# A change to a kernel

A Trainium2 kernel in raw Bass. Each change is traced through the code before it is run; then its result is given, and at the end why.

## The inputs

From the reference program:

~~~python
D_MODEL = 1024
BATCH = 1
SEQ = 1024
DEPTH = 1
MLA_HEADS = 8
MLA_Q_LORA = 256
MLA_KV_LORA = 128
MLA_NOPE_DIM = 64
MLA_ROPE_DIM = 32
MLA_V_DIM = 64
ROPE_THETA = 10000.0
Q_BLOCK = 128
SC_DIM = 256
SC_WIDTH = 3
SSD_HEADS = 4
SSD_HEAD_DIM = 64
SSD_GROUPS = 2
SSD_STATE = 128
SSD_CONV_WIDTH = 4
SSD_CHUNK = 128
FFN_DIM = 2816
FFN_CONV_WIDTH = 3
NORM_EPS = 1e-6
MLA_QK_DIM = MLA_NOPE_DIM + MLA_ROPE_DIM
MLA_OUT = MLA_HEADS * MLA_V_DIM
SSD_DIM = SSD_HEADS * SSD_HEAD_DIM
SSD_CONV_DIM = SSD_DIM + 2 * SSD_GROUPS * SSD_STATE
SSD_IN = SSD_DIM + SSD_CONV_DIM + SSD_HEADS
IN_WIDTHS = (MLA_Q_LORA, MLA_KV_LORA, MLA_ROPE_DIM, SC_DIM, SC_DIM, SC_DIM, SSD_IN)
IN_SPLITS = tuple(int(v) for v in np.cumsum(IN_WIDTHS)[:-1])
D_IN = sum(IN_WIDTHS)
D_MIX = MLA_OUT + SC_DIM + SSD_DIM
N_HEADS_A = 4
HEAD_DIM_A = 64
W_A = N_HEADS_A * 2 * HEAD_DIM_A
N_HEADS_B = 4
HEAD_DIM_B = D_MODEL // 8
W_B = N_HEADS_B * HEAD_DIM_B
CONV_W = 4
MLSTM_CHUNK = 64
EPS = 1e-6
def setup_inputs(seed=0):
    out = dict(first_inputs(seed))
    for name, value in second_inputs(seed + 1).items():
        if name != "x":
            out[name + "_2"] = value
    return out
def setup_inputs(seed=0):
    import zlib
    import numpy as np
    out = dict(_drawn_inputs(seed))
    spreads = {}
    factors = {'norm_ffn_pre': 2.82,
     'norm_ffn_post': 11.037,
     'mla_q_norm': 8.0,
     'mla_kv_norm': 8.0,
     'ssd_conv_b': 7.781,
     'ssd_dt_bias': 22.368,
     'ssd_norm': 30.112,
     'norm_a_2': 111.666,
     'norm_b_2': 96.828,
     'ssd_a_log': 8.0,
     'ffn_conv_b': 4.972,
     'norm_post_2': 13.955}
    for name, (base, spread) in spreads.items():
        noise = np.random.default_rng([zlib.crc32(name.encode()), seed]).standard_normal(out[name].shape)
        drawn = base * np.exp(spread * noise) if base else spread * noise
        out[name] = __import__('jax').numpy.asarray(drawn.astype(out[name].dtype))
    for name, factor in factors.items():
        out[name] = (out[name] * factor).astype(out[name].dtype)
    return out
~~~

## The kernel

This version passes the check below. Parts that the changes do not touch are left out, as marked.

~~~python
from contextlib import ExitStack, contextmanager
import numpy as np
import concourse.bass as bass
from concourse import mybir
ALU = mybir.AluOpType
ACT = mybir.ActivationFunctionType
AX = mybir.AxisListType
F32 = mybir.dt.float32
F32R = mybir.dt.float32r
BF16 = mybir.dt.bfloat16
I32 = mybir.dt.int32
P = 128
S = 1024
D = 1024
KT = D // P
TT = S // P
HALF = 512
MLA_HEADS, QK_DIM, NOPE, ROPE = 8, 96, 64, 32
FFN = 2816
FT = FFN // P
SSD_HEADS = 4
DIFF_HEADS = 4
ML_HEADS = 4
EPS = 1e-6
LAM_INIT = 0.8 - 0.6 * float(np.exp(-0.3 * 0))
ML_UNITS = 6
MLA_GROUPS = 2 + 2 * TT
STAGE_UNITS = [("in", 18), ("mla", 4), ("out", 2 * KT), ("ffn_first", 8),
               ("ffn", 6 * (FT // 2 - 2)), ("ffn_tail", 4), ("ffn_last", 8),
               ("diff_first", 8), ("diff", 1 + 4 * (DIFF_HEADS - 1)), ("mlstm", 5 + ML_UNITS * (ML_HEADS - 1)),
               ("merge", 3 * KT), ("out2", 2 * KT)]
# ... lines 32 to 38 stand in the diff
    for name, n in stages:
        out[name] = at
        at += n
    return out, at
UNIT0, UNITS = starts(STAGE_UNITS)
assert UNITS % 2 == 0
GROUP0, GROUPS = starts(STAGE_GROUPS)
DIFF_HALVES, ML_HALVES = 12, 14
STAGE_HALVES = [("diff", DIFF_HALVES * (DIFF_HEADS - 1) + 10), ("mlstm_first", 8),
                ("mlstm", ML_HALVES * (ML_HEADS - 1) + 6)]
HALF0, _ = starts(STAGE_HALVES)
NORMS = [("mix_pre", 1), ("q", 2), ("kv", 1), ("ssd", 2)]
POST_SQUARES = [("mix_post", 2 * KT), ("ffn_post", 2 * KT)]
SQUARE0, _ = starts(POST_SQUARES)
NORM_TILES0, _ = starts(NORMS)
NORM_INDEX = {name: i for i, (name, _) in enumerate(NORMS)}
SPLITS = [("mix_pre", 8), ("kv", 1), ("q", 2), ("mix", 2 * KT), ("y", 8),
          ("merged", 8)]
SPLIT0, _ = starts(SPLITS)
VECTORS = [("norm_mix_pre", 8), ("norm_mix_post", 8), ("norm_ffn_pre", 8), ("norm_ffn_post", 8),
           ("norm_pre_2", 8), ("mla_q_norm", 2), ("mla_kv_norm", 1),
           ("ssd_norm", 2), ("sc_conv", 2 * 3), ("ssd_conv", 6 * 5), ("dt_bias", 1), ("a_log", 1),
           ("ssd_d", 2), ("ffn_conv", FT * 2 * 4), ("gate_bias", 1), ("ml_conv", ML_HEADS * 2 * 4),
           ("norm_a", 4), ("norm_b", 4), ("inv_freq", 1), ("phase", 1), ("turn", 1), ("sign", 1),
           ("eps", 1), ("low_rows", 1)]
VEC0, NVEC = starts(VECTORS)
CONVOLVED = [0, 2, 4, 1, 3, 5]
OUT2_ORDER = [0, 1, 7, 2, 3, 4, 5, 6]
SQUARES = ["ident", "ones", "below", "rope_sum", "ahead"]
def program(nc, wts, x_in, pos, vec_in, sq_in, aug_in, lam_in, gain_in, y_out):
    spill = nc.dram_tensor("x_spill", (P, KT * S), F32).ap()
    with ExitStack() as ctx:
# ... lines 71 to 75 left out
        def sem(name):
            return ctx.enter_context(nc.semaphore(name))
        X = at("X", 0, [P, KT, S])
        RAW = at("RAW", 32, [P, KT, S])
# ... lines 80 to 84 left out
        SQ = at("SQ", 152, [P, 2, S])
# ... lines 86 to 144 left out
        DVT0 = SQ[:, 0, :]
        DV = at("DV", 20, [P, TT, P])
# ... lines 147 to 151 left out
        GR = at("GR", 156, [P, S], F32R)
        GROWS = [RAW[0:8, n, :] for n in (0, 1, 2, 3, 6, 7)]
        GHIGH = RAW[0:8, 1, :].bitcast(F32R)
# ... lines 155 to 161 left out
        MVT, MV = DVT, DV
# ... lines 163 to 181 left out
        PG = ctx.enter_context(nc.psum_tensor("PG", [P, 2, S], F32))
        PT = ctx.enter_context(nc.psum_tensor("PT", [P, 2, HALF], F32))
        PO = ctx.enter_context(nc.psum_tensor("PO", [P, 2, HALF], F32))
        POf = PO[:, :, :].rearrange("p a n -> p (a n)")
        PTf = PT[:, :, :].rearrange("p a n -> p (a n)")
# ... lines 187 to 191 left out
        g_ready = sem("g_ready")
        g_free = [sem("g_free0"), sem("g_free1")]
        dve_step = sem("dve_step")
# ... lines 195 to 206 left out
            "c_sq", "c_sum1", "c_root1", "c_x", "c_x2", "c_x2u", "c_root2", "c_n", "c_hi", "c_lo"))
        p_ready, p_free = sem("p_ready"), [sem("p_free0"), sem("p_free1")]
        in_act, ssd_scored = sem("in_act"), sem("ssd_scored")
        xbc_ready = sem("xbc_ready")
        rows_act, rows_dve = sem("rows_act"), sem("rows_dve")
        pos_in, tab_r, tab_sin = sem("pos_in"), sem("tab_r"), sem("tab_sin")
        tab_done = sem("tab_done")
        ssd_rows, sel_set = sem("ssd_rows"), sem("sel_set")
        dd_ready, e_ready = sem("dd_ready"), sem("e_ready")
        pp_ready, pv_used, ssd_x = sem("pp_ready"), sem("pv_used"), sem("ssd_x")
        ssd_acc, ssd_y = sem("ssd_acc"), sem("ssd_y")
        bt_turned, bt_kept, left_set, left_exp = (sem(n) for n in (
            "bt_turned", "bt_kept", "left_set", "left_exp"))
        xs_ready, state_sum, state_kept, cf_exp, cf_ready = (sem(n) for n in (
            "xs_ready", "state_sum", "state_kept", "cf_exp", "cf_ready"))
        krot_t, krot_kept, krot_done = sem("krot_t"), sem("krot_kept"), sem("krot_done")
        m_neg, m_exp, m_prob = sem("m_neg"), sem("m_exp"), sem("m_prob")
        t_ready = sem("t_ready")
        t_free = sem("t_free")
        pv_half, att_free = sem("pv_half"), sem("att_free")
        f_act, f_silu, f_prod, f_hi, f_lo = (sem(n) for n in (
            "f_act", "f_silu", "f_prod", "f_hi", "f_lo"))
        spilled, aug_set, aug_k, lam_loaded, lam_prod, lam_exp, lam_ready = (sem(n) for n in (
            "spilled", "aug_set", "aug_k", "lam_loaded", "lam_prod", "lam_exp", "lam_ready"))
        d_q, d_k, d_v, d_vop = (sem(n) for n in ("d_q", "d_k", "d_v", "d_vop"))
        d_scores, d_neg, d_exp, d_prob, d_tready, d_tfree, d_half = (sem(n) for n in (
            "d_scores", "d_neg", "d_exp", "d_prob", "d_tready", "d_tfree", "d_half"))
        hb_ready = sem("hb_ready")
        hb_free = [sem("hb_free0"), sem("hb_free1")]
# ... lines 236 to 241 stand in the diff
            "m_conv", "m_taps", "m_q", "m_v", "m_o", "m_vop", "m_scores"))
        m_rows = sem("m_rows")
        m_mn, m_me, m_dd, m_e, m_pp, m_used, m_abs, m_h, m_sq, m_root, m_y, m_den = (
            sem(n) for n in ("m_mn", "m_me", "m_dd", "m_e", "m_pp", "m_used", "m_abs",
                             "m_h", "m_sq", "m_root", "m_y", "m_den"))
        m_wide = sem("m_wide")
        g_sig, g_done = sem("g_sig"), sem("g_done")
        x_back, gain_in_place = sem("x_back"), sem("gain_in_place")
        o_ready, o_square, o_root, o_scaled, o_done = (sem(n) for n in (
            "o_ready", "o_square", "o_root", "o_scaled", "o_done"))
        xt_turned, xt_kept = sem("xt_turned"), sem("xt_kept")
        y_stored = sem("y_stored")
        PRIMED = {"pool": [m_rows],
                  "pe": [pv_half, d_half, m_used],
                  "act": [att_free, d_o, d_exp],
                  "dve": [hb_free[0], hb_free[1], sq_sum, m_h, m_y, d_y, m_pp, g_done, d_prob, m_prob]}
        def primed(eng, semaphore, value):
            eng.wait_ge(semaphore, value + 1)
        def v(name, k=0):
            return vec[:, VEC0[name] + k:VEC0[name] + k + 1]
        class Groups:
            done = g_ready
            def __init__(self, stage, i=0, stride=0, first=0):
                self.base, self.i, self.stride = GROUP0[stage] + first, i, stride
                assert stride % 2 == 0
            def slot(self, k):
                return (self.base + k) % 2
            def psum(self, k):
                return PG[:, self.slot(k), :]
            def before(self, pe, k):
                n = (self.base + k) // 2
                if n or not isinstance(self.i, int):
                    pe.wait_ge(g_free[self.slot(k)], self.i * (self.stride // 2) + n)
            def ready(self, eng, k):
                eng.wait_ge(g_ready, self.i * self.stride + (self.base + k + 1))
            def free(self, k):
                return g_free[self.slot(k)]
            def wait_free(self, eng, k):
                eng.wait_ge(g_free[self.slot(k)],
                            self.i * (self.stride // 2) + ((self.base + k) // 2 + 1))
# ... lines 282 to 296 left out
        class Wide:
# ... lines 298 to 301 left out
            def psum(self, k):
                return (PTf, POf)[k % 2]
            def before(self, pe, k):
                pe.wait_ge(p_free[k % 2], self.i * (self.stride // 2) + (self.base + k) // 2)
            def ready(self, eng, k):
                eng.wait_ge(p_ready, self.i * self.stride + (self.base + k + 1))
            def free(self, k):
                return p_free[k % 2]
            def wait_free(self, eng, k):
                eng.wait_ge(p_free[k % 2], self.i * (self.stride // 2) + ((self.base + k) // 2 + 1))
        DOWN = 8
        def down_bank(wide, g, k):
            def bank(m):
                return (wide, 2 * (m // 4) + m % 2) if m % 4 < 2 else (g, k + 2 * (m // 4) + m % 2)
            return bank
        def down_banks(i, behind=0):
            return down_bank(Wide(FFN_WIDE + 2 - 4 * behind, i, 4), Groups("ffn", i, 8, first=-8 * behind), 2)
        FFN_WIDE = 8
        DIFF_WIDE = FFN_WIDE + 2 + 4 * (FFN_PAIRS - 2)
        IN_DT, IN_Q, IN_KV, IN_Z, IN_SC = 0, 1, 3, 7, 12
        IN_XBC = (4, 5, 6, 9, 10, 11)
        def mixer_bank(j):
            return (j + 1) % 2 if j < 4 else j % 2
        def last_bank(n):
            return PG[:, Groups("ffn_last").slot(n), halves(n // 2)]
        def last_free(pe, n):
            g = Groups("ffn_last")
            if n < 4:
                g.before(pe, n % 2)
            else:
                g.wait_free(pe, n - 4)
        def token_bank(t):
            return (PTf, POf, PG[:, 0, :], PG[:, 1, :])[t % 4]
        def chain_rs(j):
            return (PO[:, 0, :], PT[:, 1, :])[j % 2]
        def chain_t(j, k):
            return PG[:, k % 2, halves(1)] if j % 2 else PT[:, k % 2, :]
        def chain_tn(j, k):
            if j % 2 == 0:
                return PT[:, k % 2, :]
            return T[:, 1, halves(1)] if k % 2 else PO[:, 1, :]
        def half_square(m):
            return PT[:, m % 2, :] if m < KT else T[:, 1, halves(m)]
        def unit_slot(stage, k):
            return (UNIT0[stage] + k) % 2
        NDONE = {"q": 2, "kv": 3, "ssd": 5}
        def diff_scores(t, c):
            at = c * HALF if t < 4 else 0
            return PG[:, 0, at:at + (t + 1) * P]
        def diff_neg(t, c):
            return t + 1 if t < 4 else 4 + 2 * (t - 4) + c + 1
        def mla_group(i, t, hh):
            return MLA_GROUPS * i + 2 + 2 * t + hh
        def mla_bank(t, hh, q):
            return 2 * t + hh if t < 4 else 8 + 4 * (t - 4) + 2 * hh + q
        def chunk(j):
            return slice(j * P, (j // 4 + 1) * HALF)
        def weighted(j, hh):
            return PP[:, hh, j % 2, (j % 4) * P:]
        def halves(m):
            return slice((m % 2) * HALF, (m % 2 + 1) * HALF)
        class Halves:
            def __init__(self, stage, i=0, stride=0):
                self.base, self.i, self.stride = HALF0[stage], i, stride
                assert stride % 2 == 0 and self.base % 2 == 0
            def bank(self, m):
                return PG[:, 1, halves(m)]
            def free(self, m):
                return hb_free[m % 2]
            def before(self, pe, m):
                primed(pe, hb_free[m % 2], self.i * (self.stride // 2) + (self.base + m) // 2)
            def ready(self, eng, m):
                eng.wait_ge(hb_ready, self.i * self.stride + (self.base + m + 1))
# ... lines 375 to 400 left out
        def _(pool):
            for semaphore in PRIMED["pool"]:
                pool.sem_inc(semaphore, 1)
            pool.memset(zero[:, :], 0.0).then_inc(zero_set, 1)
            pool.wait_ge(zero_set, 1)
            def split_part(i, n, q, reused=True):
# ... lines 407 to 414 left out
                pool.tensor_tensor(WL[:, slot, part], WR[:, slot, part], WH[:, slot, part].bitcast(F32),
                                   ALU.subtract).then_inc(w_split, 1)
# ... lines 417 to 474 left out
            def split_out2(n):
                u, raw, place = UNIT0["out2"] + n, WR[:, n % 2, :], UNIT0["out2"] + n - 1
                pool.wait_ge(w_loaded[n % 2], 16 * (u // 2) + 16)
                for q in range(2):
# ... lines 479 to 487 left out
                    pool.tensor_tensor(lo, raw[:, part], hi.bitcast(F32), ALU.subtract).then_inc(w_split, 1)
# ... lines 489 to 492 left out
        def _(pe):
            for semaphore in PRIMED["pe"]:
                pe.sem_inc(semaphore, 1)
# ... lines 496 to 516 left out
            def projection(stage, g, k, u, hi, lo, i=0, stride=0, between=lambda: None):
                slot = unit(stage, u, i, stride)
                g.before(pe, k)
                product(g.psum(k), [(slot, b, hi[:, b, :], lo[:, b, :]) for b in range(KT)],
                        w_used[1], (1, KT // 2), lambda: unit(stage, u, i, stride, 1), between).then_inc(g_ready, 1)
            def first_pair(stage, g, k, name, hi=HH, lo=HL):
                for b in range(KT):
                    pe.wait_ge(s_lo, SPLIT0[name] + b + 1)
                    w = slice(b * P, (b + 1) * P)
                    for n in range(2):
                        slot = unit(stage, n, q=b // (KT // 2))
                        if b == 0:
                            g.before(pe, k + n)
# ... lines 530 to 542 left out
                        if b == KT - 1:
                            m.then_inc(g_ready, 1)
# ... lines 545 to 603 left out
            def turn_tiles(g, src):
                for t in range(TT):
                    g.before(pe, t)
# ... lines 607 to 609 left out
                    m.then_inc(g_ready, 1)
            def wait_split(name):
                pe.wait_ge(s_lo, SPLIT0[name] + dict(SPLITS)[name])
            def turn(out, src, first=None):
                for t in range(TT):
                    m = pe.transpose(out[:, t * P:(t + 1) * P], src[:, t * P:(t + 1) * P], ident)
                    if first is not None and t == 0:
                        m.then_inc(first, 1)
                return m
            pe.wait_ge(consts_ready, 1)
            g = Groups("x")
            for t in range(TT):
                pe.wait_ge(x_loaded[t], 16)
                g.before(pe, t)
                turn(g.psum(t), RAW[:, t, :]).then_inc(g_ready, 1)
            norm("mix_pre")
            def mixer_rows(grp, hh, wide, k):
                pe.wait_ge(sel_set, 2 * grp + hh + 1)
                wide.before(pe, k)
# ... lines 629 to 632 left out
            def mixer_tokens(grp, wide, k):
                pe.wait_ge(xbc_ready, (1, 4)[grp])
                wide.before(pe, k)
                turn(wide.psum(k), XBC[:, grp, :]).then_inc(p_ready, 1)
# ... lines 637 to 642 left out
            def rope_rows(wide, k):
                wide.before(pe, k)
# ... lines 645 to 719 left out
            def beside(half):
# ... lines 721 to 725 left out
                elif half == 9:
                    pe.wait_ge(ssd_rows, 1)
                    turn(Wide(0).psum(0), DR).then_inc(p_ready, 1)
# ... lines 729 to 765 left out
            def keys(p, k):
                g.before(pe, k)
                product(g.psum(k), [(slot, p, KNH[:, 0, :], KNL[:, 0, :])],
                        w_used[1] if p == 0 else w_used[0] if p == 3 else None).then_inc(g_ready, 1)
            def token_values(p, k):
                g.before(pe, k)
# ... lines 772 to 776 left out
                m.then_inc(g_ready, 1)
# ... lines 778 to 783 left out
            def queries(i, hh):
                slot = unit("mla", 1 + i // 2, q=i % 2)
                k = MLA_GROUPS * i + hh
                g.before(pe, k)
                product(g.psum(k), [(slot, 4 * (i % 2) + 2 * hh + b, QNH[:, b, :], QNL[:, b, :])
                                    for b in range(2)],
                        None if hh else w_used[1 - i % 2]).then_inc(g_ready, 1)
# ... lines 791 to 793 left out
            for i in range(MLA_HEADS // 2):
                def scores(t, hh):
                    n = mla_group(i, t, hh)
                    g.before(pe, n)
# ... lines 798 to 803 left out
                    pe.matmul(g.psum(n)[:, t * P:(t + 1) * P], identb[:, :], aheadb[:, :],
                              start=False, stop=True).then_inc(g_ready, 1)
# ... lines 806 to 847 left out
            g.before(pe, 0)
            g.before(pe, 1)
            for m in half_pair("out", 0, [g.psum(n)[:, halves(0)] for n in range(2)], 0,
                               lambda b: pe.wait_ge(s_lo, SPLIT0["mix"] + b + 1)):
                m.then_inc(g_ready, 1)
            for n in range(2, KT):
                g.before(pe, n)
                half_unit("out", n, g.psum(n)[:, halves(0)], 0).then_inc(g_ready, 1)
            for n in range(KT):
                g.before(pe, KT + n)
                half_unit("out", KT + n, g.psum(KT + n)[:, halves(1)], 1,
                          (lambda b: pe.wait_ge(s_lo, SPLIT0["mix"] + KT + b + 1)) if n == 0 else lambda b: None,
                          {0: lambda: chain_sum(0), 3: lambda: chain_sums(0, 4, KT)}.get(n, lambda: None))\
                    .then_inc(g_ready, 1)
                if n == 2:
                    chain_sums(0, 0, 4)
            def prologue(stage, g, wide, j, early, middle, late):
                outs = [g.psum(0), g.psum(1), PTf, POf]
                for n in range(2):
                    g.before(pe, n)
                half_pair(stage, 0, [outs[n][:, halves(0)] for n in range(2)], 0,
                          lambda b: pe.wait_ge(c_lo, KT * j + (b + 1)), early)
                for n in (2, 3):
                    wide.before(pe, n - 2)
                    half_unit(stage, n, outs[n][:, halves(0)], 0, mid=middle if n == 2 else lambda: None)
                late()
                for m in half_pair(stage, 4, [outs[n][:, halves(1)] for n in range(2)], 1,
                                   lambda b: pe.wait_ge(c_lo, KT * (j + 1) + (b + 1))):
                    m.then_inc(g_ready, 1)
# ... lines 877 to 881 left out
            def down(banks, u, pair, i=0, stride=0):
                pe.wait_ge(f_lo, 2 * pair + 2)
                for m in range(DOWN):
# ... lines 885 to 887 left out
                    bank.before(pe, k)
# ... lines 889 to 892 left out
            def down_part(h, m, x):
                n = KT * h + m
                slot = unit("ffn_last", 4 * h + m // 2, q=m % 2)
# ... lines 896 to 908 left out
                if x == 1:
                    ins.then_inc(g_ready, 1)
            def last_downs():
                pe.wait_ge(f_lo, 2 * (FFN_PAIRS - 1))
                for m in range(4):
                    down_part(0, m, 0)
                pe.wait_ge(f_lo, 2 * FFN_PAIRS)
                for m in range(4):
                    down_part(0, m, 1)
                for m in range(4, KT):
                    for x in range(2):
                        down_part(0, m, x)
                for m in range(KT):
                    for x in range(2):
                        down_part(1, m, x)
                    if m == 0:
                        chain_sum(2)
                    if m in (3, 4):
                        chain_sums(2, 2 * m - 6, 2 * m - 4)
                    if m == 5:
                        chain_sums(2, 4, KT)
            prologue("ffn_first", Groups("ffn_first"), Wide(FFN_WIDE), 0, lambda: chain_sum(1), lambda: None,
                     lambda: chain_sums(1, 0, KT))
            with pe.Fori(0, FFN_PAIRS - 2) as i:
                g = Groups("ffn", i, 8)
                gate_up(g, 0, 0, i, 6)
                down(down_banks(i), 2, i, i, 6)
                gate_up(g, 6, 4, i, 6)
            for x in range(2):
                gate_up(Groups("ffn_tail"), 2 * x, 2 * x, stage="ffn_tail")
            last_downs()
            g = Groups("diff")
            prologue("diff_first", g, Wide(DIFF_WIDE), 2, lambda: None, lambda: chain_sum(3),
# ... lines 942 to 950 stand in the diff
            def fill(hb, stage, unit0, n, i, stride, m0=None):
                u, h, part = n // 4, (n // 2) % 2, n % 2
                slot = unit(stage, unit0 + u, i, stride, part)
                bank = n // 2 if m0 is None else m0 + h
                out = hb.bank(bank)
                if part == 0:
                    hb.before(pe, bank)
                cut = slice(h * HALF, (h + 1) * HALF)
                for b in range(part * KT // 2, (part + 1) * KT // 2):
                    w = slice(b * P, (b + 1) * P)
                    m = pe.matmul(out, WH[:, slot, w], HH[:, b, cut], start=b == 0, stop=False)
                    if b == 0 and h == 0:
                        m.then_inc(w_used[1], 1)
                    if b == KT // 2 and h == 1:
                        m.then_inc(w_used[0], 1)
                    pe.matmul(out, WH[:, slot, w], HL[:, b, cut], start=False, stop=False)
                    m = pe.matmul(out, WL[:, slot, w], HH[:, b, cut], start=False, stop=b == KT - 1)
                if part == 1:
                    m.then_inc(hb_ready, 1)
            def turn_halves(hb, m0, src, through=()):
                for m in (m0, m0 + 1):
                    hb.before(pe, m)
                    for b in range(4):
                        t = 4 * (m % 2) + b
                        ins = pe.transpose(hb.bank(m)[:, b * P:(b + 1) * P],
                                           src[:, t * P:(t + 1) * P], ident)
                        if m == m0 and b < len(through):
                            ins.then_inc(through[b], 1)
                    ins.then_inc(hb_ready, 1)
            def spread(hb, m0, lhs, rhs):
                for m in (m0, m0 + 1):
                    hb.before(pe, m)
                    pe.matmul(hb.bank(m), lhs, rhs[:, halves(m)], start=True, stop=True)\
                      .then_inc(hb_ready, 1)
            def diff_head(i, last=False):
                hb = Halves("diff", i, DIFF_HALVES)
                def next_head(n):
                    fill(hb, "diff", 1, n, i, 4)
                def scores(t, c):
                    before = 2 * t + c - (1 if 1 <= t < 4 else c if t == 0 else 0)
                    primed(pe, d_exp, i * (2 * TT) + before)
# ... lines 992 to 1008 left out
                def values(h):
                    pe.wait_ge(d_tfree, i * 12 + (4 if h == 0 else 12))
                    if h == 0:
                        pe.wait_ge(d_vop, i + 1)
                        primed(pe, d_o, i)
                    for j in range(4 * h + 4):
                        a = max(0, j * P - h * HALF)
                        m = pe.matmul(PO[:, h, a:HALF], DV[:, j, :], DPT[:, j, a:HALF],
# ... lines 1017 to 1051 left out
            pe.wait_ge(gate_rows, 1)
            turn_halves(hb, 4, GR[:, :].bitcast(F32))
            pe.wait_ge(m_sel, 1)
            spread(hb, 6, selM[:, 0, :], GR)
            def mlstm_head(i, last=False):
# ... lines 1057 to 1063 left out
                def spread_wide(n):
                    for h in range(2):
                        m = pe.matmul(PT[:, h, :], selM[:, n, :], GR[:, halves(h)], start=True, stop=True)
                    m.then_inc(m_wide, 1)
                def scores(j):
                    primed(pe, m_pp, i * TT + j)
                    for h in range(j // 4, 2):
                        a = max(h * HALF, j * P)
                        m = pe.matmul(PG[:, 0, a:(h + 1) * HALF], MK[:, j * P:(j + 1) * P],
# ... lines 1073 to 1129 left out
            def mixers(g, k, u, i=0, stride=0):
                for n in range(2):
                    slot = unit("merge", u, i, stride, n)
                    g.before(pe, k + n)
                    product(g.psum(k + n), [(slot, 4 * n + b, YH[:, 4 * n + b, :], YL[:, 4 * n + b, :])
                                            for b in range(4)], (w_used[1], w_used[0])[n])\
                        .then_inc(g_ready, 1)
# ... lines 1137 to 1142 left out
            g = Groups("merge_last")
# ... lines 1144 to 1153 left out
            def by_columns(t0, b, u, place, before=lambda t: None):
                for h in range(2):
                    unit("out2", u, q=h)
                    for t in range(t0, t0 + 4):
                        if h == 0:
                            before(t)
# ... lines 1160 to 1162 left out
            def by_tokens(t0, b, u, place, before=lambda t: None):
                unit("out2", u, q=1)
                for t in range(t0, t0 + 4):
                    before(t)
# ... lines 1167 to 1174 left out
            def merged_out(t):
                if t >= 2:
                    Groups("merge_last").wait_free(pe, t)
# ... lines 1178 to 1212 left out
        def _(act):
            for semaphore in PRIMED["act"]:
                act.sem_inc(semaphore, 1)
            step = Steps(act, act_step)
            def root(name, width):
                act.wait_ge(n_sq_used, NORM_TILES0[name] + dict(NORMS)[name])
                act.activation(RS[:, :], POf, ACT.Sqrt, bias=v("eps"), scale=1.0 / width)\
# ... lines 1220 to 1295 left out
            def in_root(name, width, out):
                act.wait_ge(n_sq_used, NORM_TILES0[name] + dict(NORMS)[name])
                act.activation(out, POf, ACT.Sqrt, bias=v("eps"), scale=1.0 / width).then_inc(n_root, 1)
# ... lines 1299 to 1389 left out
            act.activation(KR[64:128, :], POf[64:128, :], ACT.Copy).then_inc(Wide(6).free(1), 1)
            Wide(6).wait_free(act, 1)
            act.sem_inc(krot_kept, 1)
# ... lines 1393 to 1420 left out
            for i in range(MLA_HEADS // 2):
                def exp(t, hh):
# ... lines 1423 to 1428 left out
                    act.sem_inc(g.free(n), 1)
# ... lines 1430 to 1449 left out
                act.activation(RAW[:, i, :], POf, ACT.Copy).then_inc(att_free, 1)
# ... lines 1451 to 1516 left out
            def last_square(n):
                Groups("ffn_last").wait_free(act, n)
# ... lines 1519 to 1544 left out
            g = Groups("diff")
            g.ready(act, 0)
            gb = VEC0["gate_bias"]
            act.activation(GROWS[0], g.psum(0)[32:40, :], ACT.Identity,
                           bias=vec[32:40, gb:gb + 1]).then_inc(forget_in, 1)
            act.activation(GROWS[5], g.psum(0)[0:8, :], ACT.Identity, bias=vec[0:8, gb:gb + 1])\
# ... lines 1551 to 1553 left out
            act.dma_start(flat[0], GROWS[0][0:4, :]).then_inc(forget_flat, 16)
# ... lines 1555 to 1568 left out
            for at in (0, 4):
                act.dma_start(GROWS[2][at:at + 4, :], flat[0]).then_inc(forget_back, 16)
# ... lines 1571 to 1576 left out
            act.activation(DVT0, wide.psum(1), ACT.Copy).then_inc(d_v, 1)
            act.wait_ge(d_v, 1)
            act.sem_inc(wide.free(1), 1)
            g.ready(act, 2)
            act.activation(RAW[:, 4, :], g.psum(2), ACT.Silu).then_inc(g.free(2), 1)
            def diff_head(i, last=False):
                hb = Halves("diff", i, DIFF_HALVES)
# ... lines 1584 to 1601 left out
                def next_half(m):
# ... lines 1603 to 1610 left out
                    if m == 5:
                        hb.wait_free(act, 4)
                        hb.wait_free(act, 5)
                        act.sem_inc(m_v if last else d_v, 1)
# ... lines 1615 to 1629 left out
                act.activation(SQ[:, 0, :], POf, ACT.Square).then_inc(d_sq, 1)
                act.wait_ge(d_sq, i + 1)
                primed(act, d_y, i)
                act.activation(DO[:, :], POf, ACT.Copy).then_inc(d_o, 1)
                for m in (8, 9) if last else (10, 11):
# ... lines 1635 to 1638 left out
                    act.sem_inc(hb.free(m), 1)
# ... lines 1640 to 1651 left out
            for n in range(2):
                for b in (0, 1) if n == 0 else (2, 3):
                    hb = Halves("diff", DIFF_HEADS - 1, DIFF_HALVES)
# ... lines 1655 to 1663 left out
            act.sem_inc(m_o, 1)
            convolved(0)
            for m in (6, 7):
# ... lines 1667 to 1669 left out
                act.sem_inc(hb.free(m), 1)
            def mlstm_head(i, last=False):
                hb = Halves("mlstm", i, ML_HALVES)
                def next_half(m):
                    hb.ready(act, m)
                    cut, src = halves(m), hb.bank(m)
                    if m < 4:
# ... lines 1677 to 1680 left out
                        if m % 2:
                            hb.wait_free(act, m - 1)
                            hb.wait_free(act, m)
                            act.sem_inc(m_conv, 1)
# ... lines 1685 to 1690 left out
                    if m == 5:
                        hb.wait_free(act, m - 1)
                        hb.wait_free(act, m)
                        act.sem_inc(m_v, 1)
                def merge_gate(m):
# ... lines 1696 to 1698 left out
                    if m % 2:
                        hb.wait_free(act, m - 1)
                        hb.wait_free(act, m)
                        act.sem_inc(g_sig, 1)
                for j in range(TT):
# ... lines 1704 to 1713 left out
                    if j == 1:
                        act.wait_ge(m_den, i)
                        act.wait_ge(m_wide, 2 * i + 1)
                        act.activation(ME[:, :], PTf, ACT.Exp).then_inc(m_me, 1)
# ... lines 1718 to 1730 left out
                act.activation(MR[0][:, :], PTf, ACT.Abs).then_inc(m_abs, 1)
                if last:
                    merge_gate(2)
                else:
                    next_half(7)
                    act.wait_ge(m_wide, 2 * i + 2)
                    act.activation(MN[:, :], PTf, ACT.Copy).then_inc(m_mn, 2)
# ... lines 1738 to 1744 left out
                    act.sem_inc(m_vop, 1)
# ... lines 1746 to 1749 left out
                else:
# ... lines 1751 to 1755 left out
                    act.sem_inc(m_o, 1)
                primed(act, m_y, i)
                for m in (4, 5) if last else (12, 13):
# ... lines 1759 to 1762 left out
                    act.sem_inc(hb.free(m), 1)
# ... lines 1764 to 1766 left out
            def merge_gates(g, k, n, done):
                for x, buf in enumerate((MS, MS2)):
# ... lines 1769 to 1771 left out
                    act.sem_inc(g.free(k + x), 1)
# ... lines 1773 to 1782 left out
            act.wait_ge(g_ready, GROUPS)
# ... lines 1784 to 1806 left out
        def _(dve):
            for semaphore in PRIMED["dve"]:
                dve.sem_inc(semaphore, 1)
# ... lines 1810 to 1820 left out
            def norm_split(name, vname, src, lo):
                dve.wait_ge(n_sq_used, NORM_TILES0[name] + 1)
                split(name, lambda k, out: dve.scalar_tensor_tensor(
                    out, src(k), v(vname, k), POf, ALU.mult, ALU.mult), lo)
            def split(name, make, lo):
                t0, n = SPLIT0[name], dict(SPLITS)[name]
                def low(k):
                    dve.wait_ge(s_hi, t0 + k + 1)
                    if name == "mix":
                        cut = halves(k // KT)
                        dve.tensor_tensor(lo[:, k % KT, cut], RAW[:, k % KT, cut],
                                          HH[:, k % KT, cut].bitcast(F32), ALU.subtract)\
# ... lines 1833 to 1836 left out
                    dve.tensor_tensor(lo[:, k, :], raw, HI[name][:, k, :].bitcast(F32),
                                      ALU.subtract).then_inc(s_lo, 1)
                if make is None:
                    for k in range(n):
                        dve.sem_inc(s_raw, 1)
# ... lines 1842 to 1860 left out
            def chain_start(j, squares):
                primed(dve, sq_sum, squares)
                dve.sem_inc(c_sq, 1)
# ... lines 1864 to 1880 left out
            def chain_low(j, k):
                cut = halves(j)
                dve.wait_ge(c_hi, KT * j + (k + 1))
                dve.tensor_tensor(HL[:, k, cut], chain_tn(j, k), HH[:, k, cut].bitcast(F32),
                                  ALU.subtract).then_inc(c_lo, 1)
# ... lines 1886 to 1906 left out
            def softplus(rows, raw, bias, n_act):
# ... lines 1908 to 1920 left out
                step(dve.tensor_tensor(s, s, l, ALU.subtract))
# ... lines 1922 to 1925 left out
            def angles():
                step(dve.tensor_scalar(ANG, KK, v("inv_freq"), None, ALU.mult))
                step(dve.tensor_scalar(KK, ANG, 1.0 / (2 * np.pi), v("turn"), ALU.mult, ALU.add))
                step(dve.tensor_scalar(KK, KK, 12582912.0, None, ALU.add))
                step(dve.tensor_scalar(KK, KK, 12582912.0, None, ALU.subtract))
# ... lines 1931 to 1936 left out
            def table():
# ... lines 1938 to 1940 left out
                dve.sem_inc(tab_done, 1)
# ... lines 1942 to 1950 left out
            def high_and_low(rows, high, out):
                step(dve.tensor_copy(high, rows))
                return dve.scalar_tensor_tensor(out, high.bitcast(F32), v("low_rows")[0:8], rows,
                                                ALU.mult, ALU.add)
# ... lines 1955 to 1990 left out
            def tokens_set(grp, wide, k):
# ... lines 1992 to 2003 left out
                dve.sem_inc(wide.free(k), 1)
# ... lines 2005 to 2075 left out
            for k in range(3):
                dve.sem_inc(s_raw, 1)
# ... lines 2078 to 2116 left out
            dve.tensor_tensor(KNL[:, 0, :], RAW[:, 2, :], KNH[:, 0, :].bitcast(F32), ALU.subtract)\
# ... lines 2118 to 2121 left out
            def ssd_normed(k):
                dve.wait_ge(ssd_spread, 1)
                dve.scalar_tensor_tensor(RAW[:, 6 + k, :], YS[:, k, :], v("ssd_norm", k), POf,
                                         ALU.mult, ALU.mult).then_inc(n_done, 1)
            g = Groups("kv")
            for p in range(MLA_HEADS // 2):
# ... lines 2128 to 2131 left out
                if p < 2:
                    dve.wait_ge(s_hi, SPLIT0["q"] + p + 1)
                    dve.tensor_tensor(QNL[:, p, :], RAW[:, p, :], QNH[:, p, :].bitcast(F32), ALU.subtract)\
# ... lines 2135 to 2224 left out
            def low(pair, x, hi=GH, lo=GL):
                tile_no = 2 * pair + x
                dve.wait_ge(f_hi, tile_no + 1)
                dve.tensor_tensor(lo[:, x, :], PRD[:, :], hi[:, x, :].bitcast(F32),
                                  ALU.subtract).then_inc(f_lo, 1)
# ... lines 2230 to 2253 left out
            def accumulate_half(n):
                g = Groups("ffn_last")
# ... lines 2256 to 2265 left out
            for m in range(KT - 2, KT):
                Groups("ffn_last").wait_free(dve, m)
# ... lines 2268 to 2290 left out
            for m in range(2 * KT - 2, 2 * KT):
                Groups("ffn_last").wait_free(dve, m)
# ... lines 2293 to 2302 left out
            step(dve.memset(GR[:, :].bitcast(F32), 0.0))
# ... lines 2304 to 2308 left out
            step(dve.memset(DQ[:, :, :], 0.0))
            step(dve.memset(DK[:, :, :], 0.0))
            dve.sem_inc(aug_k, 1)
            dve.wait_ge(lam_exp, 1)
            step(dve.tensor_tensor(cols[:, 8:9], cols[:, 8:9], cols[:, 9:10], ALU.subtract))
            dve.tensor_scalar(cols[:, 14:15], cols[:, 8:9], LAM_INIT, -1.0, ALU.add, ALU.mult)\
               .then_inc(lam_ready, 1)
            dve.wait_ge(lam_ready, 1)
            g = Groups("diff")
            dve.wait_ge(forget_flat, 16)
            flat = [FLAT[:, n, :] for n in range(5)]
            step(dve.tensor_scalar(flat[0], flat[0], -1.0, None, ALU.mult))
            softplus(flat, None, None, 3)
            dve.tensor_scalar(flat[0], flat[0], -1.0, None, ALU.mult).then_inc(forget_made, 1)
            def slopes():
                step(dve.tensor_scalar(DK[64:66, 0, :], DK[64:66, 0, :], 0.25, None, ALU.mult))
                step(dve.tensor_scalar(DK[0:2, 1, :], DK[0:2, 1, :], 0.25, None, ALU.mult))
            g.wait_free(dve, 0)
            step(dve.memset(GROWS[1], 1.0))
            dve.wait_ge(aug_loaded, 64)
            slopes()
            dve.sem_inc(aug_set, 1)
            def gate_sums():
                dve.wait_ge(forget_back, 32)
                step(dve.tensor_tensor_scan(GROWS[3], GROWS[1], GROWS[2], 0.0,
                                            ALU.mult, ALU.add))
                step(dve.tensor_tensor(GROWS[5], GROWS[5], GROWS[3], ALU.subtract))
            def gate_scan():
                step(dve.tensor_tensor_scan(GROWS[4], GROWS[5], GROWS[5], 0.0,
# ... lines 2338 to 2348 stand in the diff
                    high, low = ((ident[:, x:x + 1] if isinstance(head, int) else ident[:, bass.ds(head + x, 1)])
                                 for x in (c, c + 4))
                    ins = dve.tensor_tensor(selM[:, n, :], high.to_broadcast([P, P]),
                                            low.to_broadcast([P, P]), ALU.add)
                    if n == 0:
                        step(ins)
                    else:
                        ins.then_inc(m_sel, 1)
            class DiffHead:
                def __init__(self, i, last=False):
                    self.i, self.last = i, last
                    self.hb = Halves("diff", i, DIFF_HALVES)
                def maxima(self, t):
                    i, b = self.i, 4 + 2 * (t % 2)
                    dve.wait_ge(d_scores, i * (2 * TT) + (2 * t + 2))
                    both = PG[:, 0, :].rearrange("p (c n) -> p c n", c=2)[:, :, 0:(t + 1) * P]
                    dve.reduce_max(cols[:, b:b + 2], both, AX.X, negate=True).then_inc(d_neg, 1)
                def maximum(self, t, c):
                    i, b = self.i, 4 + 2 * (t % 2) + c
                    dve.wait_ge(d_scores, i * (2 * TT) + (2 * t + c + 1))
                    dve.reduce_max(cols[:, b:b + 1], diff_scores(t, c), AX.X, negate=True)\
                       .then_inc(d_neg, 1)
                def normalise(self, t):
                    i, b = self.i, 10 + 2 * (t % 2)
                    n = (t + 1) * P
                    primed(dve, d_exp, i * (2 * TT) + (2 * t + 2))
                    primed(dve, d_prob, i * TT + t)
                    step(dve.reciprocal(cols[:, 2:4], cols[:, b:b + 2]))
                    step(dve.tensor_tensor(cols[:, 3:4], cols[:, 3:4], cols[:, 14:15], ALU.mult))
                    step(dve.tensor_scalar(DP[:, t % 2, 0, 0:n], DP[:, t % 2, 0, 0:n],
# ... lines 2379 to 2396 left out
                def next_operands(self):
                    i, hb = self.i, self.hb
                    dve.wait_ge(d_k, i + 2)
                    slopes()
                    hb.wait_free(dve, 0)
                    hb.wait_free(dve, 1)
                    step(dve.tensor_scalar(DQ[0:64, 0, :], NQ[0:64, :], 0.125, None, ALU.mult))
                    dve.tensor_scalar(DQ[64:128, 1, :], NQ[64:128, :], 0.125, None, ALU.mult).then_inc(d_q, 1)
                    primed(dve, d_half, 2 * i + 2)
                    turned_halves(hb, 8, DV)
                    dve.sem_inc(d_vop, 1)
                def root_half(self, h):
                    dve.wait_ge(d_root, 2 * self.i + (h + 1))
                    step(dve.reciprocal(RS[:, halves(h)], RS[:, halves(h)]))
                def output(self):
                    i = self.i
                    primed(dve, d_o, i + 1)
                    head = ((lambda n: slice(i + n, i + n + 1)) if self.last else
                            (lambda n: bass.ds(i + n, 1)))
                    step(dve.scalar_tensor_tensor(DO[:, :], DO[:, :], vec[:, head(VEC0["norm_a"])],
                                                  RS[:, :], ALU.mult, ALU.mult))
                    dve.scalar_tensor_tensor(RAW[:, head(0), :], DO[:, :], 1.0 - LAM_INIT,
                                             RAW[:, head(4), :], ALU.mult, ALU.mult).then_inc(d_y, 1)
            def turned_halves(hb, m0, out):
                for m in (m0, m0 + 1):
                    hb.ready(dve, m)
                    dve.tensor_copy(out[:, 4 * (m % 2):4 * (m % 2) + 4, :],
                                    hb.bank(m).rearrange("p (t n) -> p t n", t=4))\
                       .then_inc(hb.free(m), 1)
                hb.wait_free(dve, m0)
# ... lines 2427 to 2444 stand in the diff
                    head.tile(t)
                head.normalise(TT - 1)
                head.next_operands()
                follower = DiffHead(i + 1)
                follower.tile(0)
                head.root_half(0)
                follower.tile(1)
                head.root_half(1)
                follower.tile(2)
                head.output()
            head = DiffHead(DIFF_HEADS - 1, True)
            for t in range(ROTATED, TT):
                head.tile(t)
            head.normalise(TT - 1)
            def mlstm_taps(head, n):
                dve.wait_ge(m_conv, 2 * head + (n + 1))
                for d in (1, 2, 3):
                    c = VEC0["ml_conv"] + 4 * n + 3 - d
                    w = (vec[:, c:c + 1] if isinstance(head, int) else vec[:, bass.ds(8 * head + c, 1)])
                    ins = dve.scalar_tensor_tensor(MC[n][:, d:], MR[n][:, 0:S - d], w, MC[n][:, d:],
                                                   ALU.mult, ALU.add)
                    if d < 3:
                        step(ins)
                    else:
                        ins.then_inc(m_taps, 1)
            def exponents(head):
                dve.wait_ge(m_mn, 2 * head + 2)
                blocks = [x[:, :].rearrange("p (t n) -> p t n", t=TT) for x in (MX, MN)]
                acol = (ACOL[:, :, head:head + 1] if isinstance(head, int) else
                        ACOL[:, :, bass.ds(head, 1)])
# ... lines 2475 to 2480 left out
            dve.sem_inc(m_vop, 1)
# ... lines 2482 to 2491 left out
            class LstmHead:
# ... lines 2493 to 2496 left out
                def decayed(self, j):
# ... lines 2498 to 2502 left out
                    dve.scalar_tensor_tensor(MP[:, j % 2, j * P:], PG[:, 0, j * P:],
                                             float(P) ** -0.5, MD[:, j % 2, j * P:],
                                             ALU.mult, ALU.mult).then_inc(m_pp, 1)
                def decayed_rest(self):
                    i = self.i
                    for j in range(MERGED, TT):
                        self.decayed(j)
                        if not self.last:
                            if j == MERGED:
                                dve.wait_ge(m_wide, 2 * i + 1)
                                select(i + 1)
# ... lines 2514 to 2517 left out
                def hidden(self):
# ... lines 2519 to 2524 left out
                    step(dve.tensor_tensor(MH[:, :], POf, den[:, :], ALU.mult))
# ... lines 2526 to 2563 left out
            def merge_tile(g, k, n, tile_no):
# ... lines 2565 to 2571 left out
                dve.sem_inc(g.free(k + 1), 1)
# ... lines 2573 to 2578 left out
            def split_merged(k0, k1):
                t0 = SPLIT0["merged"]
                primed(dve, g_done, k1)
                for k in range(k0, k1):
                    dve.sem_inc(s_raw, 1)
                for k in range(k0, k1):
                    dve.wait_ge(s_hi, t0 + k + 1)
                    dve.tensor_tensor(HL[:, k, :], RAW[:, k, :], HH[:, k, :].bitcast(F32), ALU.subtract)\
                       .then_inc(s_lo, 1)
            dve.wait_ge(g_ready, GROUP0["merge_last"])
            split_merged(0, KT - 2)
            for n in range(2):
                merge_tile(Groups("merge_last"), 2 * n, n, KT - 2 + n)
# ... lines 2592 to 2688 left out
def _vectors(a):
# ... lines 2690 to 2725 left out
    put("turn", 0, np.full(32, 0.25, np.float32), 64)
# ... lines 2727 to 2764 left out
~~~

## The check

Each version is built for the chip and then run in the instruction-level simulator with its race detector on. The run must end, and the outputs must be finite and agree with the reference within bounds. A version can fail by a data race, a semaphore race, a deadlock, NaN or inf, wrong values, a read of memory that it has not written, or a refusal by the build. The simulator fills memory that was never written with NaN and refuses most reads of bytes that still belong to an earlier tile. The race detector takes semaphore waits and drains, with what follows from them, as order. Queue order serves between TensorE's matmuls and transposes, except in the row-tile case below; on another engine it does not order a compute instruction's write after an earlier compute instruction's read, whatever the distance. It also counts as data races, when nothing orders them, two engines on one PSUM bank and 32-partition quadrant, reads included; two matmuls from different row tiles of one tiling mode into one bank and quadrant; and two Pool instructions in which different Q7 cores both read or both write the same 16 partitions, the cores being counted from each operand's start partition. A wait on an engine's compute instruction covers its earlier compute instructions. Most reads of SBUF or PSUM bytes last written under another tensor's name are refused, padding included.

## Change 1, to the kernel above

~~~diff
--- before.py
+++ after.py
@@ -32,7 +32,7 @@
 FFN_PAIRS = FT // 2
 STAGE_GROUPS = [("x", TT), ("in", 18), ("kv", 8), ("mla", MLA_GROUPS * 4),
                 ("out", 2 * KT), ("ffn_first", 2), ("ffn", 8 * (FFN_PAIRS - 2)), ("ffn_tail", 4),
-                ("ffn_last", 2 * KT), ("diff", 4),
+                ("ffn_last", 2 * KT), ("diff", 3),
                 ("merge_first", 2), ("merge", 4 * (KT - 2)), ("merge_last", 4)]
 def starts(stages):
     at, out = 0, {}
@@ -236,6 +236,7 @@
         d_o, d_sq, d_root, d_y = (sem(n) for n in ("d_o", "d_sq", "d_root", "d_y"))
         aug_loaded = sem("aug_loaded")
         gate_rows, m_sel = sem("gate_rows"), sem("m_sel")
+        v_turned = sem("v_turned")
         forget_in, forget_flat, forget_made, forget_back = (sem(n) for n in (
             "forget_in", "forget_flat", "forget_made", "forget_back"))
         m_conv, m_taps, m_q, m_v, m_o, m_vop, m_scores = (sem(n) for n in (
@@ -942,9 +943,8 @@
                      lambda: chain_sums(3, 0, KT))
             projection("diff", g, 2, 0, HH, HL)
             pe.wait_ge(d_v, 1)
-            g.before(pe, 3)
-            turn(g.psum(3), DVT0[:, :]).then_inc(g_ready, 1)
-            for k in (2, 3):
+            turn(POf, DVT0[:, :]).then_inc(v_turned, 1)
+            for k in (1, 2):
                 g.wait_free(pe, k)
             for k in range(2):
                 Wide(DIFF_WIDE).wait_free(pe, k)
@@ -2338,11 +2338,11 @@
                                             ALU.max, ALU.max))
             def gate_inputs():
                 step(high_and_low(GROWS[5], GHIGH, GR[64:72, :]))
-            def gate_maxima():
-                step(dve.scalar_tensor_tensor(GROWS[3], GROWS[3], -1.0, GROWS[4], ALU.mult, ALU.subtract))
-                step(dve.tensor_scalar(GROWS[4], GROWS[4], -1.0, None, ALU.mult))
-                step(high_and_low(GROWS[4], GHIGH, GR[0:8, :]))
-                high_and_low(GROWS[3], GHIGH, GR[32:40, :]).then_inc(gate_rows, 1)
+            def gate_maximum(n, row):
+                if n == 4:
+                    step(dve.scalar_tensor_tensor(GROWS[3], GROWS[3], -1.0, GROWS[4], ALU.mult, ALU.subtract))
+                    step(dve.tensor_scalar(GROWS[4], GROWS[4], -1.0, None, ALU.mult))
+                return high_and_low(GROWS[n], GHIGH, GR[row:row + 8, :])
             def select(head):
                 for n in range(2):
                     c = 32 * n
@@ -2427,18 +2427,16 @@
                 hb.wait_free(dve, m0 + 1)
             gate_sums()
             gate_scan()
-            g.ready(dve, 3)
-            dve.tensor_copy(DV[:, :, :], g.psum(3).rearrange("p (t n) -> p t n", t=TT))\
-               .then_inc(d_vop, 1)
-            dve.wait_ge(d_vop, 1)
-            dve.sem_inc(g.free(3), 1)
-            select(0)
+            gate_inputs()
             ROTATED = 3
             DiffHead(0).tile(0)
+            dve.wait_ge(v_turned, 1)
+            dve.tensor_copy(DV[:, :, :], POf.rearrange("p (t n) -> p t n", t=TT)).then_inc(d_vop, 1)
+            select(0)
             DiffHead(0).tile(1)
-            gate_inputs()
+            gate_maximum(4, 0)
             DiffHead(0).tile(2)
-            gate_maxima()
+            gate_maximum(3, 32).then_inc(gate_rows, 1)
             with step.loop(0, DIFF_HEADS - 1, 3 * TT + 2 + 1 + 3) as i:
                 head = DiffHead(i)
                 for t in range(ROTATED, TT):
~~~

### Trace

1. Hunks in order.
- `STAGE_GROUPS`: "diff" goes from 4 groups to 3. Bases of "merge_first", "merge", "merge_last" and `GROUPS` drop by one; PG slots and `g_free` thresholds move.
- New semaphore `v_turned`.
- PE: the turn of `DVT0` goes to `POf` instead of group 3 of "diff"; the closing waits become k = 1, 2.
- DVE: `gate_maxima` becomes `gate_maximum(n, row)`, touching `GROWS[3]`, `GROWS[4]`, `GHIGH`, `GR`.
- DVE order: `gate_inputs()` first, tile 0, then the `v_turned` wait with the `DV` copy out of `POf`, `select(0)`, tile 1, one gate maximum, tile 2, the other with `gate_rows`.

2. Bases by hand, with `FFN_PAIRS` = 11: x 0, in 8, kv 26, mla 34, out 106 (18*4 = 72), ffn_first 122, ffn 124, ffn_tail 196, ffn_last 200, diff 216. Formerly merge_first 220, merge 222, merge_last 246, GROUPS 250. Now 219, 221, 245 and 249. The bases of the merge stages change from even to odd.

3. Are the counts consistent at the seam? Diff groups 216, 217, 218 use slots 0, 1, 0. After them slot 0 has 110 groups and slot 1 has 109. merge_first k=0 is group 219, slot 1, and `before` waits for 219 // 2 = 109; k=1 is 220, slot 0, with 110. Both equal the frees available, so no deadlock comes from the count. `stride % 2 == 0` still holds for the merge loop.

4. Is `POf` free when the turn writes it? Act reads it with `act.activation(DVT0, wide.psum(1), ACT.Copy).then_inc(d_v, 1)`, `wide.psum(1)` being `POf`. PE has `pe.wait_ge(d_v, 1)` before the turn. The chain uses of PO (`chain_tn(3, k)`, `chain_rs(2)`) are read by `chain_low`, and the prologue's second half waits for `c_lo` up to KT*4 before it. The write is ordered by those two waits.

5. Can PE overwrite `POf` before DVE copies it? The next printed PE write there is `values`, which for h == 0 has `pe.wait_ge(d_vop, i + 1)`, and `d_vop` is now raised by the copy itself. The copy waits for `v_turned`, on the last of eight transposes. A transpose of fp32 into PSUM and a VectorE read of PSUM are legal. For i = 0 the order is turn, `v_turned`, copy, `d_vop`, values. That closes on the `d_vop` wait.

6. Does DVE deadlock by running `DiffHead(0).tile(0)` ahead of the copy? Tile 0 needs `d_scores`, which PE raises after the turn and after `g.wait_free(pe, k)` for k = 1, 2. Act frees group 2 after the Silu. Group 1's free needs nothing past this point, since the old `g.before(pe, 3)` demanded the same 109th free of slot 1 before the group that DVE waited on. No cycle shows. Scores then write `PG[:, 0]` after group 218 (slot 0) is freed and halves write `PG[:, 1]` after group 217, so the waits cover both slots.

7. Gate rows. `GHIGH` is `RAW[0:8, 1]`, the bytes of `GROWS[1]`. `gate_inputs` overwrites it after `gate_sums`, whose scan over the ones is inside `step`. `gate_maximum(4, 0)` ends with an unstepped instruction that reads `GHIGH`; `gate_maximum(3, 32)` rewrites `GHIGH`. Is the write ordered after the read? Between them stands tile 2. Its body is left out, but `normalise` of the preceding tile has to sit in the tiles, because only `normalise(TT - 1)` is called outside, and it holds `step(dve.reciprocal(...))`. A wait on a later DVE instruction covers the earlier one. `GROWS[3]` is computed under n == 4 before its use under n == 3, and is stepped. The final `gate_rows` increment covers the earlier `GR` rows for PE. Nothing fails there.

8. `select(0)` keeps its step and its `m_sel`; PE uses `selM` only after `m_sel`. `DVT0` is rewritten by act only after later halves from PE, whose `hb_ready` covers the transposes. These close.

9. Which code names PG banks by number while waiting through `Groups`? `token_bank` does: `(PTf, POf, PG[:, 0, :], PG[:, 1, :])[t % 4]`, and PE's `merged_out` has `if t >= 2: Groups("merge_last").wait_free(pe, t)`. Before the change, t=2 waited for group 248, slot 0, the bank `PG[:, 0]` of token 2; t=3 waited for 249, slot 1, `PG[:, 1]`. Now t=2 gives group 247: slot 1, value 124. t=3 gives group 248: slot 0, value 125. Waits and banks are crossed.

10. What does token 2 then overwrite? `PG[:, 0]` holds group 248, k=3 of merge_last. DVE reads it in `merge_tile(Groups("merge_last"), 2 * n, n, KT - 2 + n)` for n=1, over groups k=2 and k=3, and releases k=3 with `dve.sem_inc(g.free(k + 1), 1)`. PE at token 2 waits only for the release of k=2, in `PG[:, 1]`.

11. Does another wait imply the release of k=3? `by_columns(t0, b, u, place, before)` calls `before(t)` per token inside one contraction block, so a block for an early merged tile does not need merged tile 7; `split_merged(0, KT - 2)` comes in DVE's queue ahead of the merge_last tiles. The printed lines give token 2 no wait for `g_free[0]` at 125. The body of `merge_tile`, including where `g.free(k)` is raised, is left out. If k=2 is released at its own read, PE's matmuls into `PG[:, 0]` run against DVE's read of group 248. If its release covers both reads, the crossing is harmless. PSUM notes in the Trainium skill say that a TensorE write and a VectorE read on one bank and quadrant collide and are not arbitrated.

12. The same parity swap makes merge_first's first product write `PG[:, 1]`, where the last mLSTM halves live, and its second `PG[:, 0]`, where scores lived. `g.before` counts `g_free` and not `hb_free`; the waits around these two products are left out, so this is a second possible conflict, not settled.

13. Weighing. The turn into PO and the gate reorder are closed by `d_v`, `d_vop`, steps and `gate_rows`. The odd group count leaves `merged_out` waiting on the opposite PG slot from the one that `token_bank(2)` writes. The forecast is a data race on PG slot 0 between the first output matmuls of token 2 and the last merge tile's read, with the release placement in the unseen `merge_tile` lines as the remaining doubt.

Verdict before the run: it fails with a data race (chance of passing: 30 in 100).

### Result

The version failed with a data race.

~~~text
PsumBankConflict: PSUM bank conflict (core 0): DVE READ(PG) and the earlier PE WRITE(PG) both use PSUM bank 0, partitions 0-31, and nothing orders them: the earlier instruction is PE instruction #8848 and engine DVE is only synchronized with PE instructions through #8839.
Prior Instruction I-6779 :  PE Matmult out=[dt.float32@PG_set:[[2048, 128], [1, 512]]] in=[dt.float32r@WH_54_set:[[2048, 128], [1, 512]], dt.float32r@HL_52_set+256:[[8192, 128], [1, 128]]] start_tensor_calc=False stop_tensor_calc=False tile_size=(128, 128) tile_position=(0, 0) 
Current Instruction I-11711 : DVE TensorTensor wait:S[g_ready]>=249 out=[dt.float32@MS2_1_137_set:[[1024, 128], [1, 1024]]] in=[dt.float32@PG_set:[[2048, 128], [1, 1024]], dt.float32@MS2_1_137_set:[[1024, 128], [1, 1024]]] op=AluOpType.mult  update:S[dve_step]++1
~~~

## Trying a fix

Steps 9 to 11 found this: `HL_52_set+256` is token 2's operand in PE's matmul, bank 0 is `PG[:, 0]`, and DVE's `g_ready` wait of 249 marks group 248, k=3. `merged_out` must wait for k=3 at t=2 and k=2 at t=3, keeping `token_bank` for its readers.

~~~diff
--- before.py
+++ after.py
@@ -1175,5 +1175,5 @@
             def merged_out(t):
                 if t >= 2:
-                    Groups("merge_last").wait_free(pe, t)
+                    Groups("merge_last").wait_free(pe, 5 - t)
             for b in range(KT - 1):
                 pe.wait_ge(s_lo, SPLIT0["merged"] + b + 1)
~~~

Token 2 now waits for `g_free[0]` at 125 and token 3 for `g_free[1]` at 124, the last releases of the banks they write. Those releases need no output matmul, so a deadlock is unlikely. The remaining risks are a left-out call with another t, or a left-out place that fixes a merge group to a bank. The stopped run had already passed the merge_first swap of step 12, which makes a hidden conflict there unlikely. Chance of passing: 86 in 100.

The patched version passed the check.

The patched version passed, though not run on a chip, and so cures the fault: tokens 2 and 3 each wait for the group in their own bank, and the deadlock that the forecast weighed did not occur. All of change 1 stays. Token 2 now waits for k=3's release, so its possible overlap with the last merge tile's read is given up; choosing banks by group slot in `token_bank` would keep it. That these releases need no output matmul rested partly on left-out lines.

## Why change 1 failed

The rule comes from the check and from the Trainium skill's page on PSUM: a PE write and a DVE access on one bank and 32-partition quadrant must be ordered, here by a wait. Before the change the even base of "merge_last" made the awaited slot and the fixed bank of `token_bank` agree. A chip could give wrong values: `MS2` could be multiplied by partly overwritten sums, and the page says that a collision is not arbitrated and returns wrong data.

The trace in hindsight. The forecast was right, and by the real cause. Steps 9 and 10 decided it, and a recount of the bases agrees with step 2.

One detail of step 4 is false: the printed `chain_low` reads `chain_tn(j, k)` and `HH`, not `chain_rs`. The verdict did not rest on it.

The open doubt of step 11 is settled: nothing ordered the PE write and the DVE read of group 248, so waiting for the release of group 247 did not cover both reads. The parity swap that step 12 suspected is in the patched version too, which keeps the odd bases and passed, so it made no conflict there. Steps 6, 7, 8 and 11 rested partly on left-out bodies, among them `tile` and `merge_tile`.

To carry over. When a change alters the number of groups in a two-slot rotation by an odd amount, check every later place that names a PSUM bank by a fixed index while its wait is computed from the group number.
